# A change to a kernel

A Trainium2 kernel in Tile for eight cores. Each change is traced through the code before it is run; then its result is given, and at the end why.

## The inputs

From the reference program:

~~~python
D_MODEL = 1024
BATCH = 1
SEQ = 2048
DEPTH = 1
HEAD_DIM = 64
ATTN_WIDTH = D_MODEL // 2
CONV_WIDTH = D_MODEL // 4
POOL_WIDTH = D_MODEL // 4
MIX_WIDTH = ATTN_WIDTH + CONV_WIDTH + POOL_WIDTH
N_Q_HEADS = ATTN_WIDTH // HEAD_DIM
N_KV_HEADS = 2
KV_WIDTH = N_KV_HEADS * HEAD_DIM
CONV_K = 3
POOL_WINDOWS = (2, 4, 8, 16)
POOL_GROUP = POOL_WIDTH // len(POOL_WINDOWS)
IN_WIDTH = ATTN_WIDTH + 2 * KV_WIDTH + 3 * CONV_WIDTH + POOL_WIDTH
D_FF = 4 * D_MODEL
WINDOW = 128
BLOCK = 128
N_BUCKETS = 32
MAX_DISTANCE = 128
EPS = 1e-6
NEG = -1e30
kernel_name = "hymba_style_conv_swa_pool_hybrid"
_drawn_inputs = setup_float32
def setup_float32(seed: int = 0) -> dict:
    key = jax.random.key(0)
    ks = jax.random.split(key, 14)
    f32 = jnp.float32
    nrm = lambda k, shape, s: jax.random.normal(k, shape, f32) * s
    return {
        "x": nrm(ks[0], (BATCH, SEQ, D_MODEL), 1.0),
        "norm1": 1.0 + nrm(ks[1], (DEPTH, D_MODEL), 0.02),
        "w_in": nrm(ks[2], (DEPTH, D_MODEL, IN_WIDTH), D_MODEL ** -0.5),
        "conv_w": nrm(ks[3], (DEPTH, CONV_K, CONV_WIDTH), CONV_K ** -0.5),
        "sinks": nrm(ks[4], (DEPTH, N_Q_HEADS), 0.5),
        "pool_w": nrm(ks[5], (DEPTH, len(POOL_WINDOWS), POOL_GROUP, POOL_GROUP), POOL_GROUP ** -0.5),
        "pool_scale": 1.0 + nrm(ks[6], (DEPTH, POOL_WIDTH), 0.02),
        "w_out": nrm(ks[7], (DEPTH, MIX_WIDTH, D_MODEL), MIX_WIDTH ** -0.5),
        "norm2": 1.0 + nrm(ks[8], (DEPTH, D_MODEL), 0.02),
        "w1": nrm(ks[9], (DEPTH, D_MODEL, D_FF), D_MODEL ** -0.5),
        "w2": nrm(ks[10], (DEPTH, D_FF, D_MODEL), D_FF ** -0.5),
        "rel_bias": nrm(ks[11], (N_BUCKETS, N_Q_HEADS), 0.2),
        "final_norm": 1.0 + nrm(ks[12], (D_MODEL,), 0.02),
    }
def setup_float32(seed=0):
    import zlib
    import numpy as np
    out = dict(_drawn_inputs(seed))
    spreads = {}
    factors = {'norm1': 3.039,
     'sinks': 64.0,
     'pool_scale': 30.387,
     'norm2': 13.27,
     'rel_bias': 3.468,
     'final_norm': 8.313}
    for name, (base, spread) in spreads.items():
        noise = np.random.default_rng([zlib.crc32(name.encode()), seed]).standard_normal(out[name].shape)
        drawn = base * np.exp(spread * noise) if base else spread * noise
        out[name] = __import__('jax').numpy.asarray(drawn.astype(out[name].dtype))
    for name, factor in factors.items():
        out[name] = (out[name] * factor).astype(out[name].dtype)
    return out
def setup_inputs():
    return {k: jnp.asarray(v).astype(jnp.bfloat16) for k, v in setup_float32(0).items()}
~~~

## The kernel

This version passes the check below.

~~~python
from contextlib import ExitStack
import ml_dtypes
import numpy as np
import concourse.bass as bass
import concourse.tile as tile
from concourse import mybir
from concourse.libnrt import PhysicalAddress
from concourse.replica_groups import get_dma_mask_from_physical, logical_to_physical_core_id
BF = mybir.dt.bfloat16
F32 = mybir.dt.float32
ALU = mybir.AluOpType
ACT = mybir.ActivationFunctionType
AX = mybir.AxisListType
D = 1024
KT = 8
W_IN = 1792
DFF = 4096
FT = 32
EPS = 1e-6
NEG = -1e30
WINS = (2, 4, 8, 16)
def input_shard_spec():
    return {"x": (None, ("core_a", "core_b", "hbm"), None)}
def _core(first, rank, node):
    return logical_to_physical_core_id(first + rank, node)
def _bucket(dist):
    n = np.maximum(dist, 0)
    nf = np.maximum(n, 1).astype(np.float32)
    large = 16 + (np.log(nf / np.float32(16)) / np.float32(np.log(8.0)) * np.float32(16)).astype(np.int32)
    large = np.minimum(large, 31)
    return np.where(n < 16, n, large)
def _consts():
    bf = ml_dtypes.bfloat16
    pair = np.concatenate([np.tile(np.eye(64), (2, 2)), np.tile(np.eye(32), (4, 4))], 1).astype(bf)
    i = np.arange(384)
    dist = 255 - i
    ok = (dist >= 0) & (dist < 128)
    onehot = np.zeros((33, 384), np.float32)
    b = _bucket(np.clip(dist, 0, 127))
    for c in range(384):
        if ok[c]:
            onehot[b[c], c] = 1.0
        else:
            onehot[32, c] = 1.0
    percore = np.zeros((8, 128, 40), np.float32)
    percore[1:, :, 0] = 1.0
    percore[0, :, 1] = NEG
    for blk in range(2):
        for half in range(2):
            w = WINS[blk * 2 + half]
            ps = slice(half * 64, half * 64 + 64)
            percore[:, ps, 2 + blk] = 1.0 / w
            for t in range(16):
                percore[:, ps, 4 + blk * 16 + t] = 1.0 / w
                percore[0, ps, 4 + blk * 16 + t] = 1.0 / min(t + 1, w)
    return onehot.astype(bf), percore, pair
def kernel(tc: tile.TileContext, ins: dict, outs: list) -> None:
    nc = tc.nc
    onehot_np, percore_np, pair_np = _consts()
    oneh_d = nc.inline_tensor(onehot_np, name="c_onehot")
    pc_d = nc.inline_tensor(percore_np, name="c_percore")
    pair_d = nc.inline_tensor(pair_np, name="c_pair")
    quad_d = nc.inline_tensor(pair_np[:, 128:256].astype(np.float32), name="c_quad")
    x_d, out_d = ins["x"][0], outs[0][0]
    w_in = ins["w_in"][0]
    w_out = ins["w_out"][0]
    w1 = ins["w1"][0]
    w2 = ins["w2"][0]
    st = ExitStack()
    with st:
        wp = st.enter_context(tc.tile_pool(name="wst", bufs=8))
        pm = st.enter_context(tc.psum_pool(name="pmm", bufs=6))
        ptp = st.enter_context(tc.psum_pool(name="ptp", bufs=2))
        cpp = st.enter_context(tc.tile_pool(name="persist", bufs=1))
        est = ExitStack()
        cp = est.enter_context(tc.tile_pool(name="early", bufs=1))
        sp = est.enter_context(tc.tile_pool(name="work", bufs=2))
        dp = st.enter_context(tc.tile_pool(name="dscr", bufs=1, space=bass.MemoryType.DRAM))
        win = cp.tile([128, KT, W_IN], BF, name="win")
        w_in_r = w_in.rearrange("(k p) n -> p k n", p=128)
        def load_win(lo, hi):
            nc.sync.dma_start(out=win[:, :, lo:hi], in_=w_in_r[:, :, lo:hi])
        rb = cp.tile([33, 8], BF, name="rb")
        zero = cp.tile([128, 128], BF, name="zero")
        nc.vector.memset(zero[:], 0.0)
        nc.vector.memset(rb[:], NEG)
        epsc = cpp.tile([128, 1], F32, name="epsc")
        nc.vector.memset(epsc[:], EPS)
        pw = cp.tile([128, 2, 128], BF, name="pw")
        nc.vector.memset(pw[:], 0.0)
        xt = cp.tile([128, 2, D], BF, name="xt")
        for b in range(2):
            nc.sync.dma_start(out=xt[:, b, :], in_=x_d[b * 128:b * 128 + 128, :])
        for k in (0, 4):
            nc.sync.dma_start(out=win[:, k:k + 4, 512:768], in_=w_in_r[:, k:k + 4, 512:768])
        load_win(0, 256)
        load_win(256, 512)
        idj = cp.tile([128, 256], BF, name="idj")
        oneh = cp.tile([33, 384], BF, name="oneh")
        nc.scalar.dma_start(out=oneh[:], in_=oneh_d[:, :])
        nc.scalar.dma_start(out=rb[0:32, :], in_=ins["rel_bias"][:, :])
        ident = idj[:, 0:128]
        flip = idj[:, 128:256]
        mst = ExitStack()
        ET = mybir.EngineType
        mst.enter_context(tc.manual_schedule(engines={ET.PE, ET.Activation, ET.DVE, ET.Pool, ET.SP}))
        g1row = cp.tile([KT, 128], BF, name="g1row")
        nc.gpsimd.dma_start(out=g1row[:], in_=ins["norm1"][0].rearrange("(k p) -> k p", p=128))
        for j in range(2):
            nc.gpsimd.affine_select(out=idj[:, j * 128:j * 128 + 128], in_=zero[:], pattern=[[(-1, 1)[j], 128]],
                                    compare_op=ALU.not_equal, fill=1.0, base=(0, -127)[j], channel_multiplier=1)
        hT = cp.tile([128, KT, 384], BF, name="hT")
        hs = cp.tile([128, KT, 16], BF, name="hs")
        hr = cp.tile([128, KT, 16], BF, name="hr")
        kvb = cp.tile([128, 3, 3, 128], BF, name="kvb")
        kTn, kTs, v = kvb[:, :, 0], kvb[:, :, 1], kvb[:, :, 2]
        rrow = cp.tile([128, 384], F32, name="rrow")
        halo = [kvb[:, 0], rrow[:, 112:128]]
        hst = ExitStack()
        hc = hst.enter_context(
            tc.collective(replica_groups=[list(range(8))], shared_outs=[hr[:], *halo], sems=2,
                          alternate_barrier_sems=True)
        )
        pc = cp.tile([128, 40], F32, name="pc")
        nc.gpsimd.dma_start(out=pc[:], in_=pc_d[bass.ds(nc.gpsimd.partition_id(), 1), :, :].rearrange("o p c -> (o p) c"))
        def to_next(sem, pairs_):
            for arm in tc.SwitchCoreId([ET.Pool], n=512):
                rank = arm.logical % 8
                first = arm.logical - rank
                node = arm.node_id_4
                me, nxt, prv = (_core(first, (rank + d) % 8, node) for d in (0, 1, 7))
                pa = PhysicalAddress.from_phys(nxt, node_id=node)
                for dst, src in pairs_:
                    hc.remote_dma(dst, src, remote_sem=hc.sems[sem], dma_engine_mask=get_dma_mask_from_physical(me, nxt),
                                  pid=pa.pnc, routing_id=pa.rid)
                hc.wait_inc(hc.sems[sem], len(pairs_) * bin(get_dma_mask_from_physical(prv, me)).count("1"),
                            acquire=[dst for dst, _ in pairs_])
        scr = dp.tile([8, 384], BF, name="scr")
        rsb = cp.tile([8, 384], BF, name="rsb")
        tb = cp.tile([128, 8, 256], BF, name="tb")
        dsq = cpp.tile([128, 1], F32, name="dsq")
        nc.scalar.activation(dsq[:], epsc[:], ACT.Sqrt)
        wps = pm.tile([128, 512], F32, name="mm")
        for i in range(6):
            n = 4 if i < 5 else 3
            nc.tensor.matmul(wps[:, 0:n * 128], lhsT=zero[:], rhs=zero[:].unsqueeze(1).to_broadcast([128, n, 128]),
                             start=True, stop=True)
        def bcast_k(g, k0, kn, n):
            return g[:, k0:k0 + kn].unsqueeze(2).to_broadcast([128, kn, n])
        ms2 = cp.tile([128, 2], F32, name="ms2")
        def sq_act(b):
            junk = sp.tile([128, D], BF, name="junk", tag="pT", bufs=4)
            nc.scalar.activation(junk[:], xt[:, b, :], ACT.Square, scale=1.0 / 32.0, accum_out=ms2[:, b:b + 1])
        KD = 5
        def norm1(b, mid=None):
            ptd = ptp.tile([128, KD, 128], BF, name="pt")
            pta = pm.tile([128, KT - KD, 128], BF, name="mm")
            for k in range(KT):
                if mid and k == 4:
                    mid()
                nc.tensor.transpose(ptd[:, k, :] if k < KD else pta[:, k - KD, :], xt[:, b, k * 128:k * 128 + 128], ident)
            ts = slice(b * 128 + 128, b * 128 + 256)
            nc.vector.tensor_tensor(out=hT[:, 0:KD, ts], in0=ptd[:], in1=bcast_k(g1, 0, KD, 128), op=ALU.mult)
            for k in range(KD, KT):
                nc.scalar.activation(hT[:, k, ts], pta[:, k - KD, :], ACT.Copy, scale=g1f[:, k:k + 1])
        def proj(cols, t0, t1, spare=False):
            ps = (ptp if spare else pm).tile([128, t1 - t0], F32, name="pt" if spare else "mm")
            for k in range(KT):
                nc.tensor.matmul(ps[:], lhsT=win[:, k, cols], rhs=hT[:, k, t0:t1], start=k == 0, stop=k == KT - 1)
            return ps
        pg = pm.tile([128, KT], BF, name="mm")
        g1 = cp.tile([128, KT], BF, name="g1")
        g1f = cp.tile([128, KT], F32, name="g1f")
        def g1_():
            nc.tensor.transpose(pg[:], g1row[:], ident[0:KT, 0:KT])
            nc.vector.tensor_copy(out=g1[:], in_=pg[:])
            nc.vector.tensor_copy(out=g1f[:], in_=g1[:])
        sq_act(0)
        pb = pm.tile([8, 384], F32, name="mm")
        def pb_pe():
            nc.tensor.matmul(pb[:], lhsT=rb[:], rhs=oneh[:], start=True, stop=True)
        def pb_ev():
            nc.scalar.activation(rsb[:], pb[:], ACT.Copy)
        norm1(0, g1_)
        norm1(1)
        psv = pm.tile([128, 2, 128], F32, name="mm")
        def v_pe(b):
            for k in range(KT):
                nc.tensor.matmul(psv[:, b, :], lhsT=hT[:, k, b * 128 + 128:b * 128 + 256], rhs=win[:, k, 640:768],
                                 start=k == 0, stop=k == KT - 1)
        pb_pe()
        pb_ev()
        v_pe(0)
        nc.sync.dma_start(out=scr[:], in_=rsb[:])
        load_win(1536, 1792)
        sinks = cp.tile([128, 8], BF, name="sinks")
        nc.sync.dma_start(out=sinks[:], in_=ins["sinks"][0].partition_broadcast(128))
        cw = cp.tile([128, 2, 3], BF, name="cw")
        for b in range(2):
            nc.sync.dma_start(
                out=cw[:, b, :], in_=ins["conv_w"][0].rearrange("k (b p) -> b p k", b=2)[b]
            )
        s = scr[:]
        nc.sync.dma_start(out=tb[:], in_=bass.AP(s.tensor, s.offset, [[1, 128], [384, 8], [1, 256]]))
        psl = cp.tile([128, 2], BF, name="psl")
        nc.sync.dma_start(out=psl[:], in_=ins["pool_scale"][0].rearrange("(b p) -> p b", b=2))
        for h in range(2):
            nc.sync.dma_start(
                out=pw[h * 64:h * 64 + 64, :, h * 64:h * 64 + 64],
                in_=ins["pool_w"][0].rearrange("(b h) c d -> h c b d", h=2)[h],
            )
        load_win(1024, 1280)
        load_win(1280, 1536)
        load_win(768, 1024)
        xr = cp.tile([128, 4, 512], BF, name="xr")
        for n in range(2):
            nc.sync.dma_start(
                out=xr[n * 64:n * 64 + 64, :, :],
                in_=x_d[:, n * 512:n * 512 + 512].rearrange("(s t) c -> t s c", s=4),
            )
        wo = cp.tile([128, KT, D], BF, name="wo")
        wo_r = w_out.rearrange("(g p) n -> p g n", p=128)
        for k in (4, 6, 0, 2):
            nc.sync.dma_start(out=wo[:, k:k + 2, :], in_=wo_r[:, k:k + 2, :])
        g2 = cpp.tile([128, KT], BF, name="g2")
        nc.sync.dma_start(out=g2[:], in_=ins["norm2"][0].rearrange("(k p) -> p k", p=128))
        pairs = cpp.tile([128, 256], BF, name="pairs")
        nc.sync.dma_start(out=pairs[:], in_=pair_d[:, :])
        quadf = cpp.tile([128, 128], F32, name="quadf")
        nc.sync.dma_start(out=quadf[:], in_=quad_d[:, :])
        pair, quad = pairs[:, 0:128], pairs[:, 128:256]
        w1_r = w1.rearrange("(k p) n -> p k n", p=128)
        w2_r = w2.rearrange("(f p) n -> p f n", p=128)
        w1c, w2c = [], []
        gfb = cpp.tile([128, 512], BF, name="gfb")
        gfq = cpp.tile([128, 256], BF, name="gfq")
        for c in range(8):
            t = wp.tile([128, KT, 512], BF, name=f"w1c{c}", tag="w")
            nc.sync.dma_start(out=t[:], in_=w1_r[:, :, c * 512:(c + 1) * 512])
            w1c.append(t)
            if c == 1:
                for n in range(2):
                    nc.sync.dma_start(out=gfb[n * 64:n * 64 + 64, :],
                                      in_=ins["final_norm"][n * 512:n * 512 + 512].partition_broadcast(64))
                for q in range(4):
                    nc.sync.dma_start(out=gfq[q * 32:q * 32 + 32, :],
                                      in_=ins["final_norm"][q * 256:q * 256 + 256].partition_broadcast(32))
        for c in range(8):
            t = wp.tile([128, 4, D], BF, name=f"w2c{c}", tag="w")
            nc.sync.dma_start(out=t[:], in_=w2_r[:, c * 4:(c + 1) * 4, :])
            w2c.append(t)
        ones = zero
        nc.vector.memset(ones[:], 1.0)
        sq_act(1)
        nc.gpsimd.tensor_copy(out=hs[:], in_=hT[:, :, 368:384])
        to_next(0, [(hr[:], hs[:])])
        nc.gpsimd.tensor_copy(out=hT[:, :, 112:128], in_=hr[:])
        rs2 = cp.tile([128, 2], F32, name="rs2")
        nc.scalar.activation(rs2[:], ms2[:], ACT.Sqrt, bias=epsc[:])
        nc.vector.reciprocal(out=rs2[:], in_=rs2[:])
        dg = cp.tile([128, 2, 2, 128], BF, name="dg")
        for b in range(2):
            nc.vector.tensor_scalar(out=dg[:, 0, b, :], in0=ident, scalar1=rs2[:, b:b + 1], scalar2=None, op0=ALU.mult)
        for b in range(2):
            nc.vector.scalar_tensor_tensor(out=dg[:, 1, b, :], in0=ident, scalar=rs2[:, b:b + 1], in1=dg[:, 0, b, :],
                                           op0=ALU.mult, op1=ALU.subtract)
        dex = cp.tile([128, 1], F32, name="dex")
        nc.scalar.activation(dex[:], epsc[:], ACT.Exp)
        psk = proj(slice(512, 640), 128, 384)
        v_pe(1)
        psq_t = {}
        def q_pe(g2_):
            psq = pm.tile([128, 2, 256], F32, name="mm")
            for gi in range(2):
                g = g2_ * 2 + gi
                for k in range(KT):
                    nc.tensor.matmul(psq[:, gi, :], lhsT=win[:, k, g * 128:g * 128 + 128], rhs=hT[:, k, 128:384],
                                     start=k == 0, stop=k == KT - 1)
            psq_t[g2_] = psq
        prr = ptp.tile([128, 256], F32, name="pt")
        def rr_pe():
            for i in range(2):
                nc.tensor.matmul(prr[:], lhsT=ones[:], rhs=dg[:, i].rearrange("p b t -> p (b t)"), start=i == 0,
                                 stop=i == 1)
        q_pe(0)
        rr_pe()
        nc.vector.tensor_copy(out=rrow[:, 128:384], in_=prr[:])
        for b in range(2):
            nc.scalar.activation(v[:, b + 1, :], psv[:, b, :], ACT.Copy, scale=rs2[:, b:b + 1])
        nc.vector.tensor_tensor(out=kTn[:, 1:3], in0=psk[:].rearrange("p (b t) -> p b t", b=2),
                                in1=rrow[:, 128:384].rearrange("p (b t) -> p b t", b=2), op=ALU.mult)
        nc.scalar.activation(kTs[64:128, 1:3], kTn[0:64, 1:3], ACT.Copy)
        nc.vector.tensor_copy(out=kTs[0:64, 1:3], in_=kTn[64:128, 1:3])
        rrow8 = cp.tile([128, 256], F32, name="rrow8")
        nc.scalar.activation(rrow8[:], rrow[:, 128:384], ACT.Copy, scale=0.125)
        kTt = ((kTn, kTs), (kTs, kTn))
        to_next(1, [(rrow[:, 112:128], rrow[:, 368:384]), (kvb[:, 0], kvb[:, 2])])
        hst.close()
        nc.gpsimd.tensor_tensor(out=rrow[:, 112:128], in0=rrow[:, 112:128], in1=pc[:, 0:1].to_broadcast([128, 16]),
                                op=ALU.mult)
        rrow2 = cp.tile([128, 258], F32, name="rrow2")
        mixT = cp.tile([128, KT, 256], BF, name="mixT")
        mx = [cp.tile([128, 8], F32, name=f"mx{b}") for b in range(2)]
        sm = [cp.tile([128, 8], F32, name=f"sm{b}") for b in range(2)]
        P = [cp.tile([128, 8, 256], BF, name=f"P{b}") for b in range(2)]
        tb0 = cp.tile([128, 8, 256], BF, name="tb0")
        nsink = cp.tile([128, 8], F32, name="nsink")
        sink32 = cp.tile([128, 8], F32, name="sink32")
        cw32 = cp.tile([128, 2, 3], F32, name="cw32")
        psl32 = cp.tile([128, 2], F32, name="psl32")
        banks, dgs, pTs = {}, {}, {}
        qT = cp.tile([128, 4, 256], BF, name="qT")
        def q_ev(g2_):
            src = psq_t[g2_][:].rearrange("p g (b t) -> p g b t", b=2)
            rr = rrow8[:].rearrange("p (b t) -> p b t", b=2)
            for gi in range(2):
                nc.vector.tensor_tensor(
                    out=qT[:, g2_ * 2 + gi, :].rearrange("p (b t) -> p b t", b=2)[:, :, ::-1], in0=src[:, gi],
                    in1=rr, op=ALU.mult)
        def s_qk(b, kv):
            for i in range(2):
                for r in range(2):
                    pr = slice(r * 64, r * 64 + 64)
                    nc.tensor.matmul(
                        banks[b, kv][r][:, i, :], lhsT=qT[pr, kv * 2 + i, b * 128:b * 128 + 128],
                        rhs=kTt[kv][r][pr, b:b + 2], start=i == 0, stop=i == 1, skip_group_check=True,
                    )
        def s_pe(b, kv):
            banks[b, kv] = [pm.tile([128, 2, 256], F32, name="mm") for _ in range(2)]
            s_qk(b, kv)
        sng = {}
        def s_max(b, kv, rs_=(0, 1)):
            if rs_[0] == 0:
                sng[b, kv] = sp.tile([128, 4, 256], F32, name="sng")
            for r in rs_:
                for i in range(2):
                    g = r * 2 + i
                    h = kv * 4 + g
                    nc.vector.tensor_tensor_reduce(
                        out=sng[b, kv][:, g, :], in0=banks[b, kv][r][:, i, :],
                        in1=(tb, tb0)[b == 0][:, kv * 4 + i * 2 + r, :], scale=-1.0, scalar=nsink[:, h:h + 1],
                        op0=ALU.add, op1=ALU.min, accum_out=mx[b][:, h:h + 1])
        def s_exp(b, kv, rs_=(0, 1)):
            for r in rs_:
                for i in range(2):
                    h = kv * 4 + r * 2 + i
                    nc.scalar.activation(P[b][:, h, :], sng[b, kv][:, r * 2 + i, :], ACT.Exp, scale=-1.0,
                                         bias=mx[b][:, h:h + 1], accum_out=sm[b][:, h:h + 1])
        es_t = {}
        def s_es(b, kv):
            hs = slice(kv * 4, kv * 4 + 4)
            es = sp.tile([128, 4], F32, name="es")
            nc.vector.tensor_tensor(out=es[:], in0=sink32[:, hs], in1=mx[b][:, hs], op=ALU.add)
            es_t[b, kv] = es
        def s_es_exp(b, kv):
            nc.scalar.activation(es_t[b, kv][:], es_t[b, kv][:], ACT.Exp)
        def s_norm(b, kv):
            hs = slice(kv * 4, kv * 4 + 4)
            smv = sm[b][:, hs]
            nc.vector.tensor_tensor(out=smv, in0=smv, in1=es_t[b, kv][:], op=ALU.add)
            nc.vector.reciprocal(out=smv, in_=smv)
            d = sp.tile([128, 4, 128], BF, name="dgs", bufs=3)
            dgs[b, kv] = d
            if kv == 0:
                nc.gpsimd.tensor_tensor(out=d[:], in0=flip.unsqueeze(1).to_broadcast([128, 4, 128]),
                                        in1=smv.unsqueeze(2).to_broadcast([128, 4, 128]), op=ALU.mult)
            else:
                for g in range(4):
                    nc.vector.tensor_scalar(out=d[:, g], in0=flip, scalar1=sm[b][:, kv * 4 + g:kv * 4 + g + 1],
                                            scalar2=None, op0=ALU.mult)
        def pt_(b, kv):
            pT = sp.tile([128, 2, 4, 128], BF, name="pT", tag="pT", bufs=4)
            pTs[b, kv] = pT
            for j in range(2):
                spare = (b, kv) == (0, 1)
                pt = (pm if spare else ptp).tile([128, 4, 128], F32, name="mm" if spare else "pt")
                for g in range(4):
                    nc.tensor.matmul(pt[:, g, :], lhsT=P[b][:, kv * 4 + g, j * 128:j * 128 + 128],
                                     rhs=dgs[b, kv][:, g], start=True, stop=True)
                if j == 0:
                    nc.vector.tensor_copy(out=pT[:, j], in_=pt[:])
                else:
                    nc.scalar.activation(pT[:, j], pt[:], ACT.Copy)
        def pv(b):
            for kv in range(2):
                po_ = pm.tile([128, 2, 128], F32, name="mm")
                for j in range(2):
                    for r in range(2):
                        nc.tensor.matmul(po_[r * 64:r * 64 + 64, :],
                                         lhsT=v[:, b + j, kv * 64:kv * 64 + 64], rhs=pTs[b, kv][:, j, r * 2:r * 2 + 2],
                                         start=j == 0, stop=j == 1, skip_group_check=True)
                dst = mixT[:, kv * 2:kv * 2 + 2, b * 128:b * 128 + 128]
                if kv == 0:
                    nc.vector.tensor_copy(out=dst, in_=po_[:])
                else:
                    nc.scalar.activation(dst, po_[:], ACT.Copy)
        ut, yt = {}, {}
        dcw = cp.tile([128, 2, 3, 128], BF, name="dcw")
        def conv_u(b):
            c0 = b * 128
            psc_ = proj(slice(1024 + c0, 1152 + c0), 126, 384)
            cs = sp.tile([128, 258], F32, name="cs", bufs=1)
            nc.scalar.activation(cs[:], psc_[:], ACT.Copy)
            psh = proj(slice(1280 + c0, 1408 + c0), 126, 384)
            u = sp.tile([128, 258], F32, name="u", bufs=2)
            nc.vector.tensor_tensor(out=u[:], in0=psh[:], in1=cs[:], op=ALU.mult)
            ub = sp.tile([128, 258], BF, name="ub")
            ut[b] = u, ub
        def conv_ub(b):
            u, ub = ut[b]
            nc.gpsimd.tensor_tensor(out=ub[:], in0=u[:], in1=rrow2[:], op=ALU.mult)
        def conv_b(b):
            psb = proj(slice(768 + b * 128, 896 + b * 128), 128, 384)
            bs = sp.tile([128, 256], F32, name="bs")
            nc.vector.tensor_tensor(out=bs[:], in0=psb[:], in1=rrow[:, 128:384], op=ALU.mult)
            yt[b] = bs
        def conv_fir(b):
            ps = pm.tile([128, 256], F32, name="mm")
            for i in range(3):
                nc.tensor.matmul(ps[:], lhsT=dcw[:, b, i, :], rhs=ut[b][1][:, i:i + 256], start=i == 0, stop=i == 2)
            nc.vector.tensor_tensor(out=mixT[:, 4 + b, :], in0=ps[:], in1=yt[b][:], op=ALU.mult)
        pt32, pwin, plt = {}, {}, {}
        ppt = {}
        def pool_pe(b):
            c0 = b * 128
            ppt[b] = proj(slice(1536 + c0, 1664 + c0), 112, 384, True)
        def pool_ev(b):
            pp = ppt[b]
            p = sp.tile([128, 272], F32, name="p")
            nc.vector.tensor_tensor(out=p[:], in0=pp[:], in1=rrow[:, 112:384], op=ALU.mult)
            pt32[b] = p
        def pool_w(b):
            cur, w = pt32[b], 1
            top = 4 if b == 0 else 16
            while w < top:
                nxt = sp.tile([128, 272], F32, name=f"win{w}", bufs=2 if w <= 2 else 1)
                lo = slice(64, 128) if w * 2 == top else slice(0, 128)
                nc.gpsimd.tensor_tensor(out=nxt[lo, w * 2 - 1:272], in0=cur[lo, w * 2 - 1:272],
                                        in1=cur[lo, w - 1:272 - w], op=ALU.add)
                if w * 2 == top:
                    pwin[b] = (cur, nxt)
                cur, w = nxt, w * 2
        def pool_c(b):
            lo, cur = pwin[b]
            nc.scalar.activation(cur[0:64, 16:272], lo[0:64, 16:272], ACT.Copy)
        def pool_f(b):
            cur, p = pwin[b][1], pt32[b]
            pl = sp.tile([128, 256], BF, name="pl")
            plt[b] = pl
            nc.gpsimd.tensor_tensor(out=cur[:, 16:32], in0=cur[:, 16:32], in1=pc[:, 4 + 16 * b:20 + 16 * b], op=ALU.mult)
            nc.gpsimd.tensor_tensor(out=cur[:, 32:272], in0=cur[:, 32:272],
                                    in1=pc[:, 2 + b:3 + b].to_broadcast([128, 240]), op=ALU.mult)
            nc.gpsimd.tensor_tensor(out=pl[:], in0=cur[:, 16:272], in1=p[:, 16:272], op=ALU.subtract)
        def pool_mix(b):
            pq = pm.tile([128, 256], F32, name="mm")
            nc.tensor.matmul(pq[:], lhsT=pw[:, b, :], rhs=plt[b][:], start=True, stop=True)
            nc.scalar.activation(mixT[:, 6 + b, :], pq[:], ACT.Copy, scale=psl32[:, b:b + 1])
        x2 = cpp.tile([128, 4, 512], F32, name="x2")
        h2T = cpp.tile([128, KT, 256], BF, name="h2T")
        pbk, xbbs = {}, {}
        def out_p(s_, ks, first, last):
            t0 = s_ * 64
            if first:
                pbk[s_] = pm.tile([128, 512], F32, name="mm")
            ps = pbk[s_]
            for k in ks:
                for n in range(2):
                    nc.tensor.matmul(ps[n * 64:n * 64 + 64, :], lhsT=mixT[:, k, t0:t0 + 64],
                                     rhs=wo[:, k, n * 512:n * 512 + 512], start=first and k == ks[0],
                                     stop=last and k == ks[-1], skip_group_check=True)
        def fin(s_, direct):
            xbb = sp.tile([128, 512], BF, name="xbb")
            xbbs[s_] = xbb
            if direct:
                nc.vector.tensor_tensor(out=xbb[:], in0=pbk[s_][:], in1=xr[:, s_, :], op=ALU.add)
            else:
                fin_x(s_)
                nc.scalar.activation(xbb[:], x2[:, s_, :], ACT.Copy)
        def fin_x(s_):
            nc.vector.tensor_tensor(out=x2[:, s_, :], in0=pbk[s_][:], in1=xr[:, s_, :], op=ALU.add)
        def tr(s_):
            t0 = s_ * 64
            pt = ptp.tile([128, 4, 128], BF, name="pt")
            for c in range(4):
                nc.tensor.transpose(pt[:, c, :], xbbs[s_][:, c * 128:c * 128 + 128], ident)
            for n in range(2):
                nc.vector.tensor_tensor(out=h2T[:, n * 4:n * 4 + 4, t0:t0 + 64], in0=pt[:, :, n * 64:n * 64 + 64],
                                        in1=bcast_k(g2, n * 4, 4, 64), op=ALU.mult)
        NF = 4
        fill = []
        def ffn1(ps, f, t0, t1):
            for k in range(KT):
                nc.tensor.matmul(ps[:, t0:t1], lhsT=w1c[f // 4][:, k, (f % 4) * 128:(f % 4) * 128 + 128],
                                 rhs=h2T[:, k, t0:t1], start=k == 0, stop=k == KT - 1, skip_group_check=True)
        q_ev(0)
        nc.vector.tensor_scalar(out=cw32[:], in0=cw[:], scalar1=1.0, scalar2=None, op0=ALU.mult)
        sinks_p = sinks[:].rearrange("p (k i r) -> p k r i", k=2, i=2)
        nc.vector.tensor_scalar(out=nsink[:].rearrange("p (k r i) -> p k r i", k=2, r=2), in0=sinks_p, scalar1=-1.0,
                                scalar2=None, op0=ALU.mult)
        for b in range(2):
            for i in range(3):
                nc.scalar.activation(dcw[:, b, i, :], ident, ACT.Copy, scale=cw32[:, b, i:i + 1])
        q_pe(1)
        q_ev(1)
        nc.vector.tensor_scalar(out=sink32[:], in0=nsink[:], scalar1=-1.0, scalar2=None, op0=ALU.mult)
        nc.scalar.activation(tb0[:, :, 0:128], tb[:, :, 0:128], ACT.Identity, bias=pc[:, 1:2])
        nc.gpsimd.tensor_copy(out=tb0[:, :, 128:256], in_=tb[:, :, 128:256])
        A, B = 1, 0
        pool_pe(0)
        s_pe(A, 0)
        s_pe(A, 1)
        pool_pe(1)
        pool_ev(0)
        s_max(A, 0)
        s_es(A, 0)
        pool_ev(1)
        s_exp(A, 0)
        s_es_exp(A, 0)
        pool_w(0)
        pool_w(1)
        s_max(A, 1)
        s_es(A, 1)
        s_norm(A, 0)
        conv_u(0)
        nc.scalar.activation(rrow2[:], rrow[:, 126:384], ACT.Square)
        conv_ub(0)
        s_exp(A, 1)
        pool_c(0)
        s_es_exp(A, 1)
        pool_f(0)
        nc.vector.tensor_scalar(out=psl32[:], in0=psl[:], scalar1=1.0, scalar2=None, op0=ALU.mult)
        s_pe(B, 0)
        s_max(B, 0)
        s_es(B, 0)
        conv_u(1)
        conv_ub(1)
        s_norm(A, 1)
        s_exp(B, 0)
        s_es_exp(B, 0)
        pool_c(1)
        pool_f(1)
        s_norm(B, 0)
        conv_b(0)
        s_pe(B, 1)
        pt_(A, 0)
        s_max(B, 1, (0,))
        conv_b(1)
        pt_(A, 1)
        pool_mix(0)
        pool_mix(1)
        conv_fir(0)
        conv_fir(1)
        s_exp(B, 1, (0,))
        s_max(B, 1, (1,))
        s_es(B, 1)
        s_exp(B, 1, (1,))
        s_es_exp(B, 1)
        pv(A)
        HI, LO = (4, 5, 6, 7), (0, 1, 2, 3)
        out_p(2, HI, True, False)
        out_p(3, HI, True, False)
        out_p(2, LO, False, True)
        s_norm(B, 1)
        pt_(B, 0)
        pt_(B, 1)
        fin(2, False)
        out_p(3, LO, False, True)
        pv(B)
        fin(3, False)
        out_p(0, HI, True, False)
        out_p(1, HI, True, False)
        tr(2)
        tr(3)
        out_p(0, LO, False, True)
        fin(0, True)
        out_p(1, LO, False, True)
        fin(1, True)
        for f in range(NF):
            fill.append(pm.tile([128, 256], F32, name="mm"))
            ffn1(fill[f], f, 128, 256)
            if f == 0:
                tr(0)
            if f == 1:
                tr(1)
        fin_x(0)
        fin_x(1)
        for f in range(NF):
            ffn1(fill[f], f, 0, 128)
        mst.close()
        est.close()
        cp = st.enter_context(tc.tile_pool(name="late", bufs=1, reuse_waits="tile"))
        sp = st.enter_context(tc.tile_pool(name="work2", bufs=2, reuse_waits="tile"))
        h1T = cp.tile([128, FT, 256], BF, name="h1T")
        NR = 5
        recv = [cp.tile([128, 8, 512 if t < 3 else 256], BF, name=f"recv{t}") for t in range(NR)]
        mine = [cp.tile([128, 512 if t < 3 else 256], BF, name=f"mine{t}") for t in range(NR)]
        cc = st.enter_context(
            tc.collective(replica_groups=[list(range(8))], shared_outs=[r[:] for r in recv], sems=NR,
                          alternate_barrier_sems=True)
        )
        mst2 = ExitStack()
        mst2.enter_context(tc.manual_schedule(engines={ET.PE, ET.Activation, ET.DVE}))
        msq = cp.tile([128, 4], F32, name="msq")
        r2 = cp.tile([128, 4], F32, name="r2")
        junk = cp.tile([128, 512], BF, name="junk")
        junk2 = cp.tile([128, 256], BF, name="junk2")
        def two(m, n):
            r = sp.tile([128, 2, n], BF, name="two")
            nc.vector.tensor_copy(out=r[:, 0], in_=m[:])
            nc.vector.tensor_tensor(out=r[:, 1], in0=m[:], in1=r[:, 0], op=ALU.subtract)
            return r
        for f in range(FT):
            if f < NF:
                ps = fill[f]
            else:
                ps = pm.tile([128, 256], F32, name="mm")
                ffn1(ps, f, 0, 256)
            r = sp.tile([128, 256], F32, name="r", bufs=3)
            nc.scalar.activation(r[:], ps[:], ACT.Relu)
            nc.vector.tensor_tensor(out=h1T[:, f, :], in0=r[:], in1=r[:], op=ALU.mult)
            if 6 <= f < 10:
                nc.scalar.activation(junk[:], x2[:, f - 6, :], ACT.Square, scale=1.0 / 32.0,
                                     accum_out=msq[:, f - 6:f - 5])
            if f == 11:
                msb = two(msq, 4)
            if f == 13:
                pp2 = ptp.tile([128, 4], F32, name="pt")
                for i in range(2):
                    nc.tensor.matmul(pp2[:], lhsT=pair, rhs=msb[:, i], start=i == 0, stop=i == 1)
                nc.vector.tensor_scalar(out=r2[:], in0=pp2[:], scalar1=EPS, scalar2=None, op0=ALU.add)
                nc.vector.reciprocal(out=r2[:], in_=r2[:])
        nc.scalar.activation(dsq[:], epsc[:], ACT.Sqrt)
        x2q = cp.tile([128, 2, 256], F32, name="x2q")
        r2q = cp.tile([128, 2], F32, name="r2q")
        for a in range(2):
            for q in range(4):
                ps_ = slice((q // 2) * 64 + a * 32, (q // 2) * 64 + a * 32 + 32)
                qs = slice(q * 32, q * 32 + 32)
                nc.gpsimd.tensor_copy(out=x2q[qs, a, :], in_=x2[ps_, 3, (q % 2) * 256:(q % 2) * 256 + 256])
                nc.gpsimd.tensor_copy(out=r2q[qs, a:a + 1], in_=r2[ps_, 3:4])
        ysb = {}
        def ffn2(t):
            if t < 3:
                w, m, t0, rc, res, gf = 512, 64, t * 64, r2[:, t:t + 1], x2[:, t, :], gfb
            else:
                w, m, t0, rc, res, gf = 256, 32, 96 + t * 32, r2q[:, t - 3:t - 2], x2q[:, t - 3, :], gfq
            ps = pm.tile([128, w], F32, name="mm")
            for f in range(FT):
                for n in range(D // w):
                    nc.tensor.matmul(ps[n * m:n * m + m, :], lhsT=h1T[:, f, t0:t0 + m],
                                     rhs=w2c[f // 4][:, f % 4, n * w:n * w + w],
                                     start=f == 0, stop=f == FT - 1, skip_group_check=True,
                                     tile_position=(0, n * m) if m == 32 else None)
                if f == (8 if t < 3 else 15) and t > 0:
                    finish(t - 1)
            y = sp.tile([128, w], F32, name="yb", tag="yb")
            yg = sp.tile([128, w], F32, name="yg", tag="yg")
            if t == NR - 1:
                mq = sp.tile([128, 1], F32, name="mql")
                nc.vector.scalar_tensor_tensor(out=y[:], in0=ps[:], scalar=rc, in1=res, op0=ALU.mult, op1=ALU.add)
                nc.scalar.activation(junk[:, 0:w], y[:], ACT.Square, scale=1.0 / 32.0, accum_out=mq[:])
                nc.vector.tensor_tensor(out=yg[:], in0=y[:], in1=gf[:], op=ALU.mult)
                ysb[t] = (mq, yg)
                return
            mq = sp.tile([128, 2], F32, name="mq")
            h = w // 2
            for n in range(2):
                ns = slice(n * h, n * h + h)
                nc.vector.scalar_tensor_tensor(out=y[:, ns], in0=ps[:, ns], scalar=rc, in1=res[:, ns],
                                               op0=ALU.mult, op1=ALU.add)
                if n == 0:
                    nc.scalar.activation(junk[:, ns], y[:, ns], ACT.Square, scale=1.0 / 32.0, accum_out=mq[:, n:n + 1])
                else:
                    nc.vector.scalar_tensor_tensor(out=junk2[:, 0:h], in0=y[:, ns], scalar=1.0 / D, in1=y[:, ns],
                                                   op0=ALU.mult, op1=ALU.mult, accum_out=mq[:, n:n + 1])
            nc.vector.tensor_tensor(out=yg[:], in0=y[:], in1=gf[:], op=ALU.mult)
            ysb[t] = (two(mq, 2), yg)
        def send(t):
            for arm in tc.SwitchCoreId([ET.Pool], n=512):
                rank = arm.logical % 8
                first = arm.logical - rank
                phys0 = logical_to_physical_core_id(first, arm.node_id_4)
                pa = PhysicalAddress.from_phys(phys0, node_id=arm.node_id_4)
                masks = [get_dma_mask_from_physical(logical_to_physical_core_id(first + r, arm.node_id_4), phys0)
                         for r in range(8)]
                cc.remote_dma(recv[t][:, rank, :], mine[t][:], remote_sem=cc.sems[t], dma_engine_mask=masks[rank],
                              pid=pa.pnc, routing_id=pa.rid)
                if rank == 0:
                    cc.wait_inc(cc.sems[t], sum(bin(m).count("1") for m in masks), acquire=[recv[t][:]])
        def finish(t):
            mq, yg = ysb[t]
            rs = sp.tile([128, 1], F32, name="rsb")
            pq = ptp.tile([128, 1], F32, name="pt")
            if t < NR - 1:
                for n in range(2):
                    for i in range(2):
                        nc.tensor.matmul(pq[:], lhsT=pair if t < 3 else quad, rhs=mq[:, i, n:n + 1], start=n + i == 0,
                                         stop=n + i == 2)
            else:
                nc.tensor.matmul(pq[:], lhsT=quadf[:], rhs=mq[:], start=True, stop=True)
            nc.scalar.activation(rs[:], pq[:], ACT.Sqrt, bias=epsc[:])
            nc.vector.reciprocal(out=rs[:], in_=rs[:])
            h = 256 if t < 3 else 144
            nc.vector.tensor_scalar(out=mine[t][:, 0:h], in0=yg[:, 0:h], scalar1=rs[:], scalar2=None, op0=ALU.mult)
            nc.scalar.activation(mine[t][:, h:], yg[:, h:], ACT.Copy, scale=rs[:])
            send(t)
        for t in range(NR):
            ffn2(t)
        finish(NR - 1)
        mst2.close()
        out_b = out_d.rearrange("(r s t) (n c) -> s n t r c", r=8, s=4, n=2)
        out_q = out_d.rearrange("(r s t) (q c) -> s q t r c", r=8, s=8, q=4)
        pid = nc.sync.partition_id()
        with tc.If(pid == 0):
            for t in range(NR):
                if t < 3:
                    for n in range(2):
                        nc.sync.dma_start(out=out_b[t, n], in_=recv[t][n * 64:n * 64 + 64])
                else:
                    for q in range(4):
                        nc.sync.dma_start(out=out_q[3 + t, q], in_=recv[t][q * 32:q * 32 + 32])
~~~

## The check

Each version is built for the chip and then run in the instruction-level simulator with its race detector on. The run must end, and the outputs must be finite and agree with the reference within bounds. A version can fail by a data race, a semaphore race, a deadlock, NaN or inf, wrong values, a read of memory that it has not written, or a refusal by the build. The simulator fills memory that was never written with NaN and refuses most reads of bytes that still belong to an earlier tile. Tile gives a tile its slot at its first write; tiles of one tag take their slots in the order in which the code first writes them, while other ready work may be reordered; a deadlock over slots is found when the kernel is built.

## Change 1, to the kernel above

~~~diff
--- before.py
+++ after.py
@@ -137,7 +137,7 @@
                             acquire=[dst for dst, _ in pairs_])
         scr = dp.tile([8, 384], BF, name="scr")
         rsb = cp.tile([8, 384], BF, name="rsb")
-        tb = cp.tile([128, 8, 256], BF, name="tb")
+        tbx = cp.tile([128, 8, 384], BF, name="tbx")
         dsq = cpp.tile([128, 1], F32, name="dsq")
         nc.scalar.activation(dsq[:], epsc[:], ACT.Sqrt)
         wps = pm.tile([128, 512], F32, name="mm")
@@ -201,7 +201,7 @@
                 out=cw[:, b, :], in_=ins["conv_w"][0].rearrange("k (b p) -> b p k", b=2)[b]
             )
         s = scr[:]
-        nc.sync.dma_start(out=tb[:], in_=bass.AP(s.tensor, s.offset, [[1, 128], [384, 8], [1, 256]]))
+        nc.sync.dma_start(out=tbx[:, :, 128:384], in_=bass.AP(s.tensor, s.offset, [[1, 128], [384, 8], [1, 256]]))
         psl = cp.tile([128, 2], BF, name="psl")
         nc.sync.dma_start(out=psl[:], in_=ins["pool_scale"][0].rearrange("(b p) -> p b", b=2))
         for h in range(2):
@@ -291,8 +291,6 @@
                                 in1=rrow[:, 128:384].rearrange("p (b t) -> p b t", b=2), op=ALU.mult)
         nc.scalar.activation(kTs[64:128, 1:3], kTn[0:64, 1:3], ACT.Copy)
         nc.vector.tensor_copy(out=kTs[0:64, 1:3], in_=kTn[64:128, 1:3])
-        rrow8 = cp.tile([128, 256], F32, name="rrow8")
-        nc.scalar.activation(rrow8[:], rrow[:, 128:384], ACT.Copy, scale=0.125)
         kTt = ((kTn, kTs), (kTs, kTn))
         to_next(1, [(rrow[:, 112:128], rrow[:, 368:384]), (kvb[:, 0], kvb[:, 2])])
         hst.close()
@@ -303,7 +301,7 @@
         mx = [cp.tile([128, 8], F32, name=f"mx{b}") for b in range(2)]
         sm = [cp.tile([128, 8], F32, name=f"sm{b}") for b in range(2)]
         P = [cp.tile([128, 8, 256], BF, name=f"P{b}") for b in range(2)]
-        tb0 = cp.tile([128, 8, 256], BF, name="tb0")
+        tbv = tbx[:].rearrange("p h (c j) -> p h c j", c=3)
         nsink = cp.tile([128, 8], F32, name="nsink")
         sink32 = cp.tile([128, 8], F32, name="sink32")
         cw32 = cp.tile([128, 2, 3], F32, name="cw32")
@@ -312,11 +310,11 @@
         qT = cp.tile([128, 4, 256], BF, name="qT")
         def q_ev(g2_):
             src = psq_t[g2_][:].rearrange("p g (b t) -> p g b t", b=2)
-            rr = rrow8[:].rearrange("p (b t) -> p b t", b=2)
+            rr = rrow[:, 128:384].rearrange("p (b t) -> p b t", b=2)
             for gi in range(2):
-                nc.vector.tensor_tensor(
+                nc.vector.scalar_tensor_tensor(
                     out=qT[:, g2_ * 2 + gi, :].rearrange("p (b t) -> p b t", b=2)[:, :, ::-1], in0=src[:, gi],
-                    in1=rr, op=ALU.mult)
+                    scalar=0.125, in1=rr, op0=ALU.mult, op1=ALU.mult)
         def s_qk(b, kv):
             for i in range(2):
                 for r in range(2):
@@ -337,8 +335,9 @@
                     g = r * 2 + i
                     h = kv * 4 + g
                     nc.vector.tensor_tensor_reduce(
-                        out=sng[b, kv][:, g, :], in0=banks[b, kv][r][:, i, :],
-                        in1=(tb, tb0)[b == 0][:, kv * 4 + i * 2 + r, :], scale=-1.0, scalar=nsink[:, h:h + 1],
+                        out=sng[b, kv][:, g, :].rearrange("p (c j) -> p c j", c=2),
+                        in0=banks[b, kv][r][:, i, :].rearrange("p (c j) -> p c j", c=2),
+                        in1=tbv[:, kv * 4 + i * 2 + r, 1:3] if b else tbv[:, kv * 4 + i * 2 + r, 0:3:2], scale=-1.0, scalar=nsink[:, h:h + 1],
                         op0=ALU.add, op1=ALU.min, accum_out=mx[b][:, h:h + 1])
         def s_exp(b, kv, rs_=(0, 1)):
             for r in rs_:
@@ -349,7 +348,7 @@
         es_t = {}
         def s_es(b, kv):
             hs = slice(kv * 4, kv * 4 + 4)
-            es = sp.tile([128, 4], F32, name="es")
+            es = sp.tile([128, 4], F32, name="es", bufs=4)
             nc.vector.tensor_tensor(out=es[:], in0=sink32[:, hs], in1=mx[b][:, hs], op=ALU.add)
             es_t[b, kv] = es
         def s_es_exp(b, kv):
@@ -359,15 +358,11 @@
             smv = sm[b][:, hs]
             nc.vector.tensor_tensor(out=smv, in0=smv, in1=es_t[b, kv][:], op=ALU.add)
             nc.vector.reciprocal(out=smv, in_=smv)
-            d = sp.tile([128, 4, 128], BF, name="dgs", bufs=3)
+            d = sp.tile([128, 4, 128], BF, name="dgs", bufs=4)
             dgs[b, kv] = d
-            if kv == 0:
-                nc.gpsimd.tensor_tensor(out=d[:], in0=flip.unsqueeze(1).to_broadcast([128, 4, 128]),
-                                        in1=smv.unsqueeze(2).to_broadcast([128, 4, 128]), op=ALU.mult)
-            else:
-                for g in range(4):
-                    nc.vector.tensor_scalar(out=d[:, g], in0=flip, scalar1=sm[b][:, kv * 4 + g:kv * 4 + g + 1],
-                                            scalar2=None, op0=ALU.mult)
+            for g in range(4):
+                nc.vector.tensor_scalar(out=d[:, g], in0=flip, scalar1=sm[b][:, kv * 4 + g:kv * 4 + g + 1],
+                                        scalar2=None, op0=ALU.mult)
         def pt_(b, kv):
             pT = sp.tile([128, 2, 4, 128], BF, name="pT", tag="pT", bufs=4)
             pTs[b, kv] = pT
@@ -442,7 +437,7 @@
                 cur, w = nxt, w * 2
         def pool_c(b):
             lo, cur = pwin[b]
-            nc.scalar.activation(cur[0:64, 16:272], lo[0:64, 16:272], ACT.Copy)
+            nc.vector.tensor_copy(out=cur[0:64, 16:272], in_=lo[0:64, 16:272])
         def pool_f(b):
             cur, p = pwin[b][1], pt32[b]
             pl = sp.tile([128, 256], BF, name="pl")
@@ -492,24 +487,25 @@
             for k in range(KT):
                 nc.tensor.matmul(ps[:, t0:t1], lhsT=w1c[f // 4][:, k, (f % 4) * 128:(f % 4) * 128 + 128],
                                  rhs=h2T[:, k, t0:t1], start=k == 0, stop=k == KT - 1, skip_group_check=True)
-        q_ev(0)
         nc.vector.tensor_scalar(out=cw32[:], in0=cw[:], scalar1=1.0, scalar2=None, op0=ALU.mult)
         sinks_p = sinks[:].rearrange("p (k i r) -> p k r i", k=2, i=2)
         nc.vector.tensor_scalar(out=nsink[:].rearrange("p (k r i) -> p k r i", k=2, r=2), in0=sinks_p, scalar1=-1.0,
                                 scalar2=None, op0=ALU.mult)
+        q_ev(0)
         for b in range(2):
             for i in range(3):
                 nc.scalar.activation(dcw[:, b, i, :], ident, ACT.Copy, scale=cw32[:, b, i:i + 1])
         q_pe(1)
         q_ev(1)
         nc.vector.tensor_scalar(out=sink32[:], in0=nsink[:], scalar1=-1.0, scalar2=None, op0=ALU.mult)
-        nc.scalar.activation(tb0[:, :, 0:128], tb[:, :, 0:128], ACT.Identity, bias=pc[:, 1:2])
-        nc.gpsimd.tensor_copy(out=tb0[:, :, 128:256], in_=tb[:, :, 128:256])
+        nc.gpsimd.tensor_scalar(out=tbx[:, :, 0:128], in0=tbx[:, :, 128:256], scalar1=pc[:, 1:2], scalar2=None,
+                                op0=ALU.add)
         A, B = 1, 0
         pool_pe(0)
         s_pe(A, 0)
         s_pe(A, 1)
         pool_pe(1)
+        s_pe(B, 0)
         pool_ev(0)
         s_max(A, 0)
         s_es(A, 0)
@@ -520,59 +516,56 @@
         pool_w(1)
         s_max(A, 1)
         s_es(A, 1)
+        s_exp(A, 1)
+        s_es_exp(A, 1)
+        s_max(B, 0)
+        s_es(B, 0)
+        pool_c(0)
+        pool_f(0)
         s_norm(A, 0)
         conv_u(0)
         nc.scalar.activation(rrow2[:], rrow[:, 126:384], ACT.Square)
+        s_pe(B, 1)
+        s_exp(B, 0)
+        s_es_exp(B, 0)
         conv_ub(0)
-        s_exp(A, 1)
-        pool_c(0)
-        s_es_exp(A, 1)
-        pool_f(0)
-        nc.vector.tensor_scalar(out=psl32[:], in0=psl[:], scalar1=1.0, scalar2=None, op0=ALU.mult)
-        s_pe(B, 0)
-        s_max(B, 0)
-        s_es(B, 0)
+        pool_c(1)
+        pool_f(1)
+        s_max(B, 1)
+        s_es(B, 1)
         conv_u(1)
         conv_ub(1)
+        nc.vector.tensor_scalar(out=psl32[:], in0=psl[:], scalar1=1.0, scalar2=None, op0=ALU.mult)
         s_norm(A, 1)
-        s_exp(B, 0)
-        s_es_exp(B, 0)
-        pool_c(1)
-        pool_f(1)
+        pt_(A, 0)
+        s_exp(B, 1)
+        s_es_exp(B, 1)
+        conv_b(0)
         s_norm(B, 0)
-        conv_b(0)
-        s_pe(B, 1)
-        pt_(A, 0)
-        s_max(B, 1, (0,))
+        pt_(A, 1)
         conv_b(1)
-        pt_(A, 1)
         pool_mix(0)
         pool_mix(1)
         conv_fir(0)
         conv_fir(1)
-        s_exp(B, 1, (0,))
-        s_max(B, 1, (1,))
-        s_es(B, 1)
-        s_exp(B, 1, (1,))
-        s_es_exp(B, 1)
+        s_norm(B, 1)
         pv(A)
+        pt_(B, 0)
+        pt_(B, 1)
+        pv(B)
         HI, LO = (4, 5, 6, 7), (0, 1, 2, 3)
         out_p(2, HI, True, False)
+        out_p(2, LO, False, True)
+        fin(2, False)
         out_p(3, HI, True, False)
-        out_p(2, LO, False, True)
-        s_norm(B, 1)
-        pt_(B, 0)
-        pt_(B, 1)
-        fin(2, False)
         out_p(3, LO, False, True)
-        pv(B)
         fin(3, False)
         out_p(0, HI, True, False)
-        out_p(1, HI, True, False)
+        out_p(0, LO, False, True)
+        fin(0, True)
         tr(2)
         tr(3)
-        out_p(0, LO, False, True)
-        fin(0, True)
+        out_p(1, HI, True, False)
         out_p(1, LO, False, True)
         fin(1, True)
         for f in range(NF):
~~~

### Trace

Step 1. The hunks, in order.
- `tb` [128,8,256] becomes `tbx` [128,8,384]. The bias DMA now writes columns 128:384.
- `rrow8` and its ScalarE write are gone. `tb0` is gone, and `tbv` views `tbx` as three chunks of 128.
- `q_ev` reads `rrow[:, 128:384]` through `scalar_tensor_tensor` with 0.125.
- `s_max` uses [128,2,128] operands, taking chunks 1:3 for b=1 and 0:3:2 for b=0.
- `es` goes to bufs=4 and `dgs` to bufs=4. `s_norm` runs wholly on VectorE, and `pool_c` moves to VectorE.
- `q_ev(0)` moves after `nsink`. The two `tb0` writes become one GpSimd `tensor_scalar` into `tbx[:, :, 0:128]`.
- The attention, conv and pool calls, `pt_`, `pv`, `out_p`, `fin` and `tr` are reordered. This touches tags mm (6), pt (2), sng (2), pT (4) and xbb (2).

Step 2. Does the bias still carry the right values? The DMA puts old `tb` columns 0:128 in chunk 1 and 128:256 in chunk 2. The Pool line writes chunk 0 = chunk 1 + `pc[:,1:2]`, which is NEG on core 0 and 0 elsewhere (`percore[0, :, 1] = NEG`).
For b=1, `1:3` gives chunks 1 and 2, the old `tb`. For b=0, `0:3:2` gives chunks 0 and 2, the old `tb0`.
NEG + NEG is -2e30, finite in bf16. Head index `kv*4+i*2+r` is unchanged. Chunk 0 is written by that Pool line before `s_max(B,0)` reads it, and chunks 1 and 2 by the SP DMA; Tile's access tracking supplies the waits. The values are equal to the old ones.

Step 3. Is the new `s_max` legal? in0 is PSUM, in1 and out are SBUF, so there is one PSUM tensor. All three are [128,2,128], with partition from dim 0. Two free dims likely fit.
Does `accum_out` [128,1] fold both free dims? The accumulator holds one value per partition over the instruction's element stream, and the output is a single column. The Trainium skill does not state more on an accumulator over two free dims; a small doubt remains.

Step 4. Is `q_ev` right? `(psq * 0.125) * rr`: 0.125 is a power of two, so scaling either factor gives the same product. in0 is PSUM, in1 SBUF. `rrow[:,128:384]` is written by the `prr` copy earlier on VectorE. The remote halo lands in 112:128, disjoint from the read.
No other reader of `rrow8`, `tb` or `tb0` remains in the printed lines: `s_max` and `q_ev` were the only ones.

Step 5. Is the GpSimd `tensor_scalar` legal? It touches SBUF only; `pc` is a per-partition fp32 column, and in and out are disjoint columns. Its Pool neighbours are the halo multiply before and `pool_w(0)` after. It waits for the `tbx` DMA, which waits for `scr`, `rsb` and `pb`, none of which depends on later Pool work.

Step 6. PSUM tag mm, six slots, in first-write order from here: A0a, A0b, A1a, A1b, B0a, B0b, psc0, psh0, B1a, B1b, psc1, psh1, psb0, psb1, pq0, pq1, fir0, fir1, poA×2, ptB1×2, poB×2, pbk2, pbk3, pbk0, pbk1, fill0..3.
- A0a..B0b fill all six, needing psq0 and psq1 gone. `q_ev(0)` and `q_ev(1)` precede on VectorE and need only `q_pe` and `rrow`.
- psc0/psh0 take A0's slots, freed by `s_max(A,0)`. B1 takes A1's, freed by `s_max(A,1)`. psc1/psh1 take B0's, freed by `s_max(B,0)`. Each freeing line precedes `conv_u(0)`'s multiply on VectorE.
- Middle: psb0 and psb1 follow the `cs` copy and the `u` product. pq0 and pq1 need `s_max(B,1)`, which VectorE issues before `conv_u(1)`'s product. po tiles need the two `conv_b` products; ptB1 needs the two `pool_mix` copies; poB needs the fir products.
- Last: at fill3, pbk0, pbk1 (held for `fin_x(0)`, `fin_x(1)`) and four fills are live, which is six. pbk2 and pbk3 were freed by `fin(2)` and `fin(3)`.
Every slot returns.

Step 7. SBUF rotations. sng: B0 needs A0, freed by `s_exp(A,0)`, before anything on ScalarE that needs B0; B1 needs `s_exp(A,1)`, issued before `s_exp(B,0)`. es: `s_es(B,0)` now precedes `s_norm(A,0)` on VectorE itself, which two slots would block; bufs=4 holds all four. dgs likewise four of four. pT: junk×2, A0, A1, then B0 and B1 reuse the junk slots. cs, one buffer: the second write waits for u0 on VectorE, ahead of which stand only `s_norm(A,0)` and earlier work, needing ScalarE instructions already issued.

Step 8. Does xbb lock? `fin(0, True)` writes the third xbb before `tr(2)` in the code, with two slots. Its VectorE write waits for xbb2's readers, the PE transposes of `tr(2)`. On PE these follow `out_p(0, LO, ...)` and need only xbb2 and a pt slot; the pt slots were freed by the `pt_(B,0)` copies.
VectorE's multiply of `tr(2)` stands behind `fin(0)`, but PE's transposes do not need it: `tr(2)` and `tr(3)` take the two pt slots. `fin(1)` waits for `tr(3)`, which precedes `out_p(1)` on PE. The wait crosses engines without a cycle, provided slot waits may look past code order; the w2c loads placed ahead of the `ffn1` lines that free the w1c slots need the same.

Step 9. Pool versus VectorE. Pool order: bias add, `pool_w(0)`, `pool_w(1)`, `pool_f(0)`, `conv_ub(0)`, `pool_f(1)`, `conv_ub(1)`. `pool_c(0)` needs `pool_w(0)`; `pool_f(0)` needs `pool_c(0)`. `conv_ub(0)` needs u0 and `rrow2`, both issued without waiting on Pool's later work. `pool_c(1)` follows u0 and needs only `pool_w(1)`. win1 and win2 have two slots for two blocks. No cycle.

Step 10. Does `s_pe(B,0)` moving earlier stall the exchange between cores? It reads `kvb[:, 0]`, acquired in `to_next(1)`. The send needs `rrow`, `psk`, `psv` and `v`, all issued earlier on their engines. No core's send depends on `s_pe(B,0)`, so the ring makes progress.

Step 11. ScalarE order: `s_exp(A,0)`, `s_exp(A,1)`, cs0, `rrow2`, `s_exp(B,0)`, cs1, `pt_(A,0)` j=1, `s_exp(B,1)`, `pt_(A,1)` j=1, mixes, `pv`. The `pt_(A,0)` copy needs PE past `conv_u(1)`, whose slots come from `s_max(B,0)`; closed. `psl32` is issued before `pool_mix`.
`out_p` now runs HI then LO per strip, with `start` only on k=4 and `stop` on k=3: one group per column half. Strips 2 and 3 read tokens of A, and `pv(B)` precedes strips 0 and 1.

Step 12. Space: `tb`, `tb0` and `rrow8` free 9216 bytes per partition; `tbx` takes 6144, dgs 1024 more, es little. Use falls.

Step 13. Weighing: no fault was found. The riskiest new access is the third xbb write in `fin(0, True)`, closed by the PE transposes of `tr(2)`, which need nothing from it. The residual doubts are the two-dim accumulator and that slot wait. The forecast is a pass.

Verdict before the run: it passes the check (chance of passing: 83 in 100).

### Result

The version passed the check.

## Why change 1 passed

A near version deadlocked:

~~~text
concourse.bass_interp.DeadlockException: Deadlock detected!
Tile es_3036 (needed by I-3037, InstTensorTensor from kernel.py::352) is waiting for a slot of tag 'es' (without tag= or offset=, a tile's tag is its name) of pool 'work' (bufs=2); all of that tag's slots are held by es_2998, es_3024.
Tile w2c0_271 (needed by I-272, InstDMACopy from kernel.py::250) is waiting for a slot of tag 'w' of pool 'wst' (bufs=8); all of that tag's slots are held by w1c0_249, w1c1_251, w1c2_259, w1c3_261, w1c4_263, w1c5_265, w1c6_267, w1c7_269.
If the tiles on a line above must be live at the same time, raise bufs= for their tag or give some of them another tag.
[cut]
~~~

From that version to this one:

~~~diff
--- before.py
+++ after.py
@@ -349,5 +349,5 @@
         def s_es(b, kv):
             hs = slice(kv * 4, kv * 4 + 4)
-            es = sp.tile([128, 4], F32, name="es")
+            es = sp.tile([128, 4], F32, name="es", bufs=4)
             nc.vector.tensor_tensor(out=es[:], in0=sink32[:, hs], in1=mx[b][:, hs], op=ALU.add)
             es_t[b, kv] = es
@@ -359,5 +359,5 @@
             nc.vector.tensor_tensor(out=smv, in0=smv, in1=es_t[b, kv][:], op=ALU.add)
             nc.vector.reciprocal(out=smv, in_=smv)
-            d = sp.tile([128, 4, 128], BF, name="dgs", bufs=3)
+            d = sp.tile([128, 4, 128], BF, name="dgs", bufs=4)
             dgs[b, kv] = d
             for g in range(4):
@@ -488,9 +488,9 @@
                 nc.tensor.matmul(ps[:, t0:t1], lhsT=w1c[f // 4][:, k, (f % 4) * 128:(f % 4) * 128 + 128],
                                  rhs=h2T[:, k, t0:t1], start=k == 0, stop=k == KT - 1, skip_group_check=True)
-        q_ev(0)
         nc.vector.tensor_scalar(out=cw32[:], in0=cw[:], scalar1=1.0, scalar2=None, op0=ALU.mult)
         sinks_p = sinks[:].rearrange("p (k i r) -> p k r i", k=2, i=2)
         nc.vector.tensor_scalar(out=nsink[:].rearrange("p (k r i) -> p k r i", k=2, r=2), in0=sinks_p, scalar1=-1.0,
                                 scalar2=None, op0=ALU.mult)
+        q_ev(0)
         for b in range(2):
             for i in range(3):
~~~

The reorder moves `s_max(B, 0)` and `s_es(B, 0)` ahead of `s_norm(A, 0)`. Each `es` tile is last read in `s_norm`, by `in1=es_t[b, kv][:]` on VectorE. So `s_es(A, 0)`, `s_es(A, 1)` and `s_es(B, 0)` write three tiles before any is released.

With two slots the third write waits for `s_norm(A, 0)`, which stands behind it in the fixed VectorE order set by `manual_schedule`. That is a cycle on one engine. The near version's message shows it: `es_3036` waits while `es_2998` and `es_3024` hold all slots, by the code's order B0 against A0 and A1. The `w2c0_271` line likely follows from it: the w1c slots are freed only by later `ffn1` work.

The line that keeps this version right is `es = sp.tile([128, 4], F32, name="es", bufs=4)`: four blocks, four slots.

The same diff also raises `dgs` to 4 and moves `q_ev(0)`. By the printed order A0, A1 and B0 fill three `dgs` slots, and `pt_(A, 0)` and `pt_(A, 1)` precede `s_norm(B, 1)`, so three would probably do; not run. The moved `q_ev(0)` shares no `es` slot. The rule comes from the message and the code's order.

On a chip. No chip run of this version is shown, and a pass in the simulator leaves that open.

The trace in hindsight. The forecast was right. Step 7 decided it: "`s_es(B,0)` now precedes `s_norm(A,0)` on VectorE itself, which two slots would block; bufs=4 holds all four". The near version's message confirms exactly that.

Step 11 is incomplete in "`s_exp(A,0)`, `s_exp(A,1)`, cs0, `rrow2`, `s_exp(B,0)`, cs1, `pt_(A,0)` j=1, `s_exp(B,1)`, `pt_(A,1)` j=1, mixes, `pv`": the list skips the `s_es_exp` calls, and its last part leaves out the `pt_(B,0)` and `pt_(B,1)` copies, which come between the two `pv` calls. The conclusion stands.

Step 4 is false in "`s_max` and `q_ev` were the only ones": the two writes of `tb0`, on ScalarE and GpSimd, also read `tb`. The diff replaces both, so it is still true that no reader of the old tiles remains.

The pass settles the doubt of step 8 for the checker: the third `xbb` write does not lock. The `accum_out` over [128,2,128] operands is accepted, and no wrong output shows. Step 8 made its result depend on how slot waits work, and gave the `w2c` loads of the passing kernel as a precedent.

To carry over. When calls are reordered under a manual schedule, count for each tag how many tiles are written before the first one's last reader on the same engine, and compare that with `bufs`.
